# A change to a kernel

A Trainium2 kernel in raw Bass. Each change is traced through the code before it is run; then its result is given, and at the end why.

## The inputs

From the reference program:

~~~python
D_MODEL = 1024
BATCH = 1
SEQ = 256
DEPTH = 2
N_A = DEPTH // 2
N_B = DEPTH - N_A
D_FF = 2816
LRU_WIDTH = D_MODEL
LRU_BLOCKS = 4
LRU_BW = LRU_WIDTH // LRU_BLOCKS
CONV_W = 4
LRU_C = 8.0
N_HEADS = 16
HEAD_DIM = 64
D_ATTN = N_HEADS * HEAD_DIM
Q_BLOCK = 128
EPS = 1e-6
GRID_W = 64
CTX_LEN = 256
FOUR_GROUPS = 4
FOUR_GC = D_MODEL // 8
FOUR_WIDTH = FOUR_GROUPS * FOUR_GC
NA_HEADS = 8
NA_HEAD_DIM = D_MODEL // 16
NA_WIDTH = NA_HEADS * NA_HEAD_DIM
NA_WIN_ROWS = 8
NA_WIN_COLS = 16
POOL_SIZES = (2, 4, 8, 16)
POOL_GC = D_MODEL // len(POOL_SIZES)
MLP_HIDDEN = 4 * D_MODEL
N_MOD = 6
RMS_EPS = 1e-6
N_EVEN = (DEPTH + 1) // 2
N_ODD = DEPTH // 2
_drawn_inputs = setup_inputs
def setup_inputs(seed=0):
    out = dict(first_inputs(seed))
    for name, value in second_inputs(seed + 1).items():
        if name != "x":
            out[name + "_2"] = value
    return out
def setup_inputs(seed=0):
    import zlib
    import numpy as np
    out = dict(_drawn_inputs(seed))
    spreads = {}
    factors = {'ffn1_norm': 8.0,
     'mix_norm': 4.568,
     'a_b_r': 8.0,
     'a_b_i': 8.0,
     'kv_norm': 5.112,
     'k_norm': 8.0,
     'q_norm': 8.0,
     'ffn2_norm': 8.0,
     'norm1_g_2': 7.466,
     'norm2_g_2': 14.7,
     'q_norm_g_2': 24.853,
     'k_norm_g_2': 8.0,
     'rpb_2': 64.0,
     'pool_scale_2': 28.168}
    for name, (base, spread) in spreads.items():
        noise = np.random.default_rng([zlib.crc32(name.encode()), seed]).standard_normal(out[name].shape)
        drawn = base * np.exp(spread * noise) if base else spread * noise
        out[name] = __import__('jax').numpy.asarray(drawn.astype(out[name].dtype))
    for name, factor in factors.items():
        out[name] = (out[name] * factor).astype(out[name].dtype)
    return out
~~~

## The kernel

This version passes the check below. Parts that the changes do not touch are left out, as marked.

~~~python
from contextlib import ExitStack
import numpy as np
from concourse import bass, mybir
F32 = mybir.dt.float32
F32R = mybir.dt.float32r
ALU = mybir.AluOpType
ACT = mybir.ActivationFunctionType
AX_X = mybir.AxisListType.X
P = 128
D = 1024
T = 256
NC = D // P
# ... lines 13 to 16 left out
CONV = 4
# ... lines 18 to 21 left out
UNIT = 1024
RING = 8
# ... lines 24 to 33 left out
for _name, _mods in MODS_AT.items():
# ... lines 35 to 37 left out
    for _j, _m in enumerate(_mods):
# ... lines 39 to 45 left out
PHASES = [("ffn0", 0), ("rec", 8), ("gates", 12), ("wout", 8), ("ffn1", 0),
          ("k", 8), ("v", 8), ("ffn2", 0), ("q", 8), ("wo", 8), ("ffn3", 0),
          ("k2", 4), ("f2", 4), ("q2", 4), ("v2", 4), ("four", 2), ("woe", 8), ("mlp0", 0), ("pool", 2), ("mlp1", 0)]
AT = {}
_n = 0
for _name, _count in PHASES:
    AT[_name] = _n
    _n += len(ORDER[_name]) if _name in ORDER else _count
UNITS = _n
assert UNITS % RING == 0
# ... lines 56 to 59 left out
MOD_UNIT = {}
for _name, _groups in HOME.items():
    _m = [n for n, (kind, _) in enumerate(ORDER[_name]) if kind == "mod"]
    for _i, _p in enumerate(_m):
        MOD_UNIT[AT[_name] + _p] = (_groups[_i // 4], _i % 4)
MOD_ACC, MOD_FREE = {}, {}
for _name, _groups in HOME.items():
    for _i, _g in enumerate(_groups):
        MOD_ACC[_g] = _g % 2
        MOD_FREE[_g] = max([g + 1 for g in range(_g) if MOD_ACC[g] == MOD_ACC[_g]], default=0)
MOD_BACK = {}
# ... lines 71 to 79 stand in the diff
COL["cond"] = NC * len(SMALL)
COL["bmod"] = COL["cond"] + 2 * NC
COL["kg"] = COL["bmod"] + 2 * NMOD * NC
COL["qg"], COL["qg2"], COL["kg2"] = COL["kg"] + 1, COL["kg"] + 2, COL["kg"] + 3
NSMALL = COL["kg"] + 4
CC = {"ident": 0, "ones": 128, "tri": 256, "stick": 384, "colmask": 768}
NCONST = CC["colmask"] + HD
# ... lines 87 to 89 left out
TY = {n: NC * i for i, n in enumerate(["cond", "cond2", "negabs", "e", "den", "q", "q2", "poly", "sp4", "nsp4", "relu",
                                       "G1", "Gc", "G2", "H1", "H2", "Gp", "s", "na", "na_rest", "tok", "tok_scale", "s_third", "brh", "bih", "kcol", "kh", "kh1", "kh2", "kh3",
                                       "ky", "ky1", "ky2", "ky3"])}
OPS = {n: i for i, n in enumerate("ffn0 mix0 y ffn1 kv ffn2 mix1 att ffn3 even mixed mlp0 pool mlp1".split())}
ACC = {n: i for i, n in enumerate("ffn0 rec gate wout ffn1 k v ffn2 q wo ffn3 k2 fq2 v2 woe mlp0 pool mlp1".split())}
RD = {n: i for i, n in enumerate("ffn0 rec gate wout ffn1 k v ffn2 wo ffn3 k2 fq2 v2 woe mlp0 pool mlp1".split())}
NORMS = "start ffn0 wout ffn1 ctx ffn2 wo ffn3 woe pool".split()
NRM = {n: i for i, n in enumerate(NORMS)}
NORM_BANK = {n: 0 for n in ("start", "wout", "ctx", "wo", "ffn3", "woe", "pool")}
PE_SUMS = ["ffn3"]
POOL_SUMS = {"ctx": 0}
DVE_SUMS = {n: i for i, n in enumerate(n for n in NORMS if n not in PE_SUMS and n not in POOL_SUMS)}
ROOTS = {n: i for i, n in enumerate(n for n in NORMS if n != "ffn2")}
# ... lines 103 to 109 left out
UP_BANK = [4, 5, 7, 6] + [4 + 2 * (_j % 2) for _j in range(PLAIN, FFS)]
NA_PUMP = [AT["woe"] + _n for _n in (4, 5, 6, 7, 8, 9, 9, 10)]
GATE_UNITS = [AT["gates"] + _n for _n in (0, 1, 2, 4, 8, 9, 10, 11)]
R_UNITS = [AT["gates"] + _n for _n in (3, 6)]
I_UNITS = [AT["gates"] + _n for _n in (5, 7)]
FFN_AT = {f"ffn{_n}": _n for _n in range(4)}
STEPS = {"ffn0": 0, "ffn1": FFS, "ffn2": 2 * FFS, "ffn3": 3 * FFS, "mlp0": 4 * FFS, "mlp1": 4 * FFS + MLS}
class Signals:
    def __init__(self, sem):
# ... lines 119 to 128 left out
        self.lo_ready = sem("lo_ready")
        self.unit_used = sem("unit_used")
        self.operand_hi = sem("operand_hi")
        self.operand_ready = sem("operand_ready")
# ... lines 133 to 178 left out
        self.lru_y = sem("lru_y")
# ... lines 180 to 251 left out
def build(nc, stream, x_in, ctx_in, small, consts, late, poolmat, tab, out):
    with ExitStack() as es:
        def sb(name, cols, dt=F32):
            return es.enter_context(nc.sbuf_tensor(name, [P, cols], dt))
        raw = sb("raw", RING * UNIT)
        w_hi = sb("w_hi", RING * UNIT, F32R)
        w_lo = sb("w_lo", RING * UNIT, F32R)
# ... lines 259 to 268 left out
        buf = [sb(f"buf{n}", 2048) for n in range(5)]
        buf5 = sb("buf5", NC * (T + CONV - 1))
# ... lines 271 to 274 left out
        u_both, u_hi = u_all[:, :, 0:2 * T], u_all[:, :, T:3 * T]
        u_hif = u_t[:, :].bitcast(F32).rearrange("p (k t) -> p k t", k=NC)[:, :, T:3 * T]
        m_lo = u_all[:, :, 2 * T + 4:3 * T + 8]
        hid_hi = hid_hi_t[:, :].rearrange("p (s t) -> p s t", s=2)
        hid_lo = hid_lo_t[:, :].rearrange("p (s t) -> p s t", s=2)
        hid_hif = hid_hi_t[:, :].bitcast(F32).rearrange("p (s t) -> p s t", s=2)
        ff_hi = hid_hi_t[:, :].rearrange("p (s t) -> p s t", s=4)
        ff_lo = hid_lo_t[:, :].rearrange("p (s t) -> p s t", s=4)
# ... lines 283 to 288 stand in the diff
        mod_acc = [buf[0][:, 0:512], buf[0][:, 512:1024]]
        ctx_acc = [buf[0][:, 1024:1536], buf[0][:, 1536:2048]]
        ms, root_t = nrm[:, 0:512], nrm[:, 512:1024]
        head_rs = buf5[:, 1536:2048]
        n_att = 2 * STICK
        z_slots = [buf[3 + n // 2][:, (n % 2) * n_att:(n % 2 + 1) * n_att] for n in range(4)]
        sp_slots = [buf5[:, 0:n_att], buf5[:, n_att:2 * n_att], nrm[:, 0:n_att]]
        q_tok = [[buf[0][:, 1024:1536], buf[0][:, 1536:2048]], [buf5[:, 1536:2048], buf[3][:, 1536:2048]]]
        eps_ms = buf[4][:, 1536:1792]
        na_slots = [buf5[:, 0:512], buf5[:, 512:1024], nrm[:, 0:512], nrm[:, 512:1024]]
# ... lines 299 to 301 left out
        def ck(t, k=NC):
            return t[:, :].rearrange("p (k t) -> p k t", k=k)
# ... lines 304 to 315 left out
        def half(b):
            return slice(b * 512, (b + 1) * 512)
        def bank2(b):
            return psum[:, b, :].rearrange("p (k t) -> p k t", k=2)
# ... lines 320 to 323 left out
        S = Signals(sem)
        raw_landed = [sem(f"raw_landed{n}") for n in range(RING // 2)]
# ... lines 326 to 328 left out
        def _(sp):
            sp.dma_start(prm[:, :], small).then_inc(S.params_in, 16)
            def load(pair, src, i=0):
                slot = pair % (RING // 2)
                sp.dma_start(raw[:, 2 * slot * UNIT:2 * (slot + 1) * UNIT], src).then_inc(raw_landed[slot], 16)
            for pair in range(RING // 2):
# ... lines 335 to 340 left out
            with sp.Fori(1, UNITS // RING) as i:
                for slot in range(RING // 2):
                    sp.wait_ge(S.lo_ready, RING * i + 2 * slot + 2 - RING)
                    load(slot, stream[i * (RING // 2) + slot])
            sp.wait_ge(S.out_done, 4 * 16)
        @block.gpsimd
        def _(pool):
# ... lines 348 to 363 left out
            def last_unit(g):
                return max(c for c, (group, _) in MOD_UNIT.items() if group == g)
            def sum_groups(name):
                for g in HOME[name]:
                    l, at = GROUPS[g][0], 4 * GROUPS[g][1]
                    pool.wait_ge(S.lo_ready, last_unit(g) + 1)
# ... lines 370 to 377 left out
            for n, name in enumerate(NORMS):
                if name == "ffn0":
                    sum_groups("ffn0")
                if name == "ctx":
                    pool.wait_ge(S.acc_ready, 4 * ACC["wout"] + 4)
                    pool.dma_start(buf[3][:, :], ctx_in).then_inc(S.ctx_in, 16)
                    sum_groups("ffn1")
                if name == "woe":
# ... lines 386 to 388 left out
                    pool.dma_start(buf5[:, 0:NLATE], late).then_inc(S.late_in, 16)
# ... lines 390 to 393 left out
                    pool.wait_ge(S.na_max, 16)
                    pool.dma_start(buf[2][:, :], poolmat).then_inc(S.poolmat_in, 16)
                    sum_groups("mlp0")
                if name in POOL_SUMS:
                    sum_squares(n)
        @block.scalar
        def _(act):
# ... lines 401 to 411 stand in the diff
                sc.activation(w_hi[:, u], raw[:, u], ACT.Copy).then_inc(S.hi_ready, 1)
            def pump_to(last):
                while nxt[0] <= min(last, UNITS - 1):
                    split_hi(nxt[0])
                    nxt[0] += 1
            def pump_one(last):
                if nxt[0] <= min(last, UNITS - 1):
# ... lines 419 to 433 left out
            def gain_operand(gain, name, norm=True, early=0, t0=0):
                for b in range(4):
                    x_updated(name, b)
                    for k in (2 * b, 2 * b + 1):
                        sc.activation(u_hi[:, k, t0:t0 + T], x[:, k, :], ACT.Identity, scale=col(gain, k))\
                          .then_inc(S.operand_hi, 1)
# ... lines 440 to 450 left out
            def normed_operand(n, shift):
                for k in range(NC):
                    act.wait_ge(S.full_ready, NC * n + k + 1)
                    sc.activation(u_hi[:, k, 0:T], ck(buf[3])[:, k, :], ACT.Identity, bias=shift(k))\
                      .then_inc(S.operand_hi, 1)
            def swiglu(name):
# ... lines 457 to 466 left out
                for j in range(FFS - 2):
                    hidden(j, unit_at(name, "down", j) if j >= 2 else 0)
                    pump_to(c0 + RING + j if j < 2 else unit_at(name, "down", j))
# ... lines 470 to 475 left out
            def context_hi(k):
                act.wait_ge(S.ctx_full, k + 1)
                sc.activation(u_hi[:, k, T:2 * T], ck(buf[3])[:, k, :], ACT.Identity, bias=part(0, 0, k, 1))\
# ... lines 479 to 482 left out
            def mlp_hi(name, gain, b):
                x_updated(name, b)
                for k in (2 * b, 2 * b + 1):
                    sc.activation(u_hi[:, k, 0:T], x[:, k, :], ACT.Identity, scale=ty(gain, k)).then_inc(S.operand_hi, 1)
# ... lines 487 to 489 left out
            def sqrelu(name):
# ... lines 491 to 493 left out
                def pumped(j):
                    return min(unit_at(name, "up", j + 1) + 1 + RING + int(name == "mlp0" and j < MLS - 3), last - 1 - 2 * (j == MLS - 2)) if j + 1 < MLS else last - 1
# ... lines 496 to 508 left out
                for j in range(MLS):
                    hidden(j)
                    if j == 0:
                        pump_to(c0 + RING)
                    elif j == 1:
                        pump_to(c0 + 5 + RING)
# ... lines 515 to 519 left out
            def first_hi(b):
                x_updated("start", b)
                for k in (2 * b, 2 * b + 1):
                    sc.activation(u_hi[:, k, 0:T], x[:, k, :], ACT.Identity, scale=col("ffn1_0", k))\
                      .then_inc(S.operand_hi, 1)
# ... lines 525 to 541 left out
            pump_to(AT["gates"] + 6)
            xc = ck(buf[0])
# ... lines 544 to 550 left out
            r, ig, tn = ck(buf[2]), ck(buf[3]), ck(buf[4])
# ... lines 552 to 555 left out
            def r_gate(n):
# ... lines 557 to 559 left out
                for k in (2 * n, 2 * n + 1):
                    sc.activation(r[:, k, :], bank2(n)[:, k % 2, :], ACT.Tanh, bias=ty("brh", k), scale=0.5).then_inc(S.r_read, 1)
            def i_gate(n):
                act.wait_ge(S.i_ready, n + 1)
                for k in (2 * n, 2 * n + 1):
                    sc.activation(ig[:, k, :], bank2(n)[:, k % 2, :], ACT.Tanh, bias=ty("bih", k), scale=0.5).then_inc(S.i_read, 1)
# ... lines 566 to 574 left out
                    sc.activation(r[:, k, :], r[:, k, :], ACT.Exp, bias=ty("nsp4", k), scale=ty("nsp4", k)).then_inc(S.lru_decay, 1)
            def mult_root(b):
                act.wait_ge(S.lru_m2, b + 1)
                sc.activation(buf[4][:, half(b)], buf[4][:, half(b)], ACT.Sqrt).then_inc(S.lru_sqrt, 1)
            def gelu(b):
                act.wait_ge(S.acc_read, 4 * RD["gate"] + b + 1)
                sc.activation(buf[1][:, half(b)], buf[1][:, half(b)], ACT.Gelu_apprx_tanh).then_inc(S.gelu_done, 1)
# ... lines 582 to 588 stand in the diff
            pump_to(AT["gates"] + 8)
            sc.preload_act_table_set("exp_and_others")
            r_gate(0)
            r_tanh(0)
            xc_hi(2)
            pump_to(AT["gates"] + 9)
            r_gate(1)
            decay(0)
            xc_hi(3)
            i_gate(0)
            r_gate(2)
            pump_to(AT["gates"] + 10)
            i_gate(1)
            r_gate(3)
            r_tanh(1)
# ... lines 604 to 630 stand in the diff
            pump_to(AT["ffn1"] + AHEAD - 1)
            gain_operand("ffn2_0", "wout", early=AT["ffn1"] + 8)
            swiglu("ffn1")
            gain_operand("kv", "ffn1", early=AT["k"] + AHEAD, t0=T)
            gain_operand("ffn1_1", "ffn1", norm=False)
            pump_to(AT["v"] + 4)
            act.wait_ge(S.ms_psum, NRM["ffn1"] + 1)
            for b in range(4):
# ... lines 639 to 699 left out
            def attended_hi(g):
                act.wait_ge(S.o_ready, g + 1)
                sc.activation(u_hi[:, g, 0:T], psum[:, 5, T:2 * T], ACT.Copy).then_inc(S.operand_hi, 1)
# ... lines 703 to 754 left out
            def four_hi(g):
                act.wait_ge(S.dft3, g + 1)
                sc.activation(u_hi[:, g, 0:T], psum[:, 7, 0:T], ACT.Copy).then_inc(S.operand_hi, 1)
# ... lines 758 to 781 left out
            pt = [buf[0][:, 0:1024], buf5[:, 1024:2048]]
# ... lines 783 to 793 left out
            def na_hi(m):
                act.wait_ge(S.na_o, m + 1)
                sc.activation(u_hi[:, 4 + m, 0:T], bank2(7)[:, m % 2, :], ACT.Copy).then_inc(S.operand_hi, 1)
# ... lines 797 to 846 left out
        def _(dve):
            ve = nc.vector
            nxt = [0]
            chain = [0]
            def link(ins):
                chain[0] += 1
                ins.then_inc(S.dve_chain, 1)
                dve.wait_ge(S.dve_chain, chain[0])
            def split_lo(c):
# ... lines 856 to 863 stand in the diff
                c = ty("cond", 2 * k + which)
                if k == 0:
                    return ve.tensor_scalar(acc, w, c, None, ALU.mult)
                return ve.scalar_tensor_tensor(acc, w, c, acc, ALU.mult, ALU.add)
            def mac_done(ins):
                macs[0] += 1
                ins.then_inc(S.mod_mac, 1)
            def modulate(c, g, q):
                dve.wait_ge(raw_landed[(c % RING) // 2], 16 * (c // RING + 1))
# ... lines 873 to 882 left out
                w = [raw[:, (c % RING) * UNIT + kk * 512:(c % RING) * UNIT + (kk + 1) * 512] for kk in range(2)]
                if q:
                    dve.wait_ge(S.lo_ready, c - MOD_BACK[c] + 1)
                mac_done(accumulate(acc, w[0], 2 * q, 0))
                first = macs[0]
                if ctx:
                    mac_done(accumulate(ctx_acc[n], w[0], 2 * q, 1))
                dve.wait_ge(S.mod_mac, first)
                ins = accumulate(acc, w[1], 2 * q + 1, 0)
                if ctx:
                    mac_done(ins)
                    dve.wait_ge(S.mod_mac, first + 1)
                    ins = accumulate(ctx_acc[n], w[1], 2 * q + 1, 1)
                ins.then_inc(S.lo_ready, 1)
            def pump_to(last):
                while nxt[0] <= min(last, UNITS - 1):
                    split_lo(nxt[0])
                    nxt[0] += 1
# ... lines 901 to 921 left out
            def update_x(name, coef=None, banks=range(4)):
                for b in banks:
# ... lines 924 to 927 left out
                    else:
                        for k in (2 * b, 2 * b + 1):
                            ins = ve.scalar_tensor_tensor(x[:, k, :], bank2(b)[:, k % 2, :], coef(k), x[:, k, :],
                                                          ALU.mult, ALU.add)
                    ins.then_inc(S.acc_read, 1)
            def gain_operand_lo(op, gain, first=0, end=NC):
                for k in range(first, end):
                    dve.wait_ge(S.operand_hi, NC * OPS[op] + k + 1)
                    ve.scalar_tensor_tensor(u_lo(k), x[:, k, :], col(gain, k), u_hif[:, k, 0:T],
                                            ALU.mult, ALU.subtract).then_inc(S.operand_ready, 1)
# ... lines 938 to 944 left out
            def update_and_operand(name, op, gain, coef, t0=0):
                for b in range(5):
# ... lines 947 to 950 left out
                    if b:
                        for k in (2 * b - 2, 2 * b - 1):
                            dve.wait_ge(S.operand_hi, NC * OPS[op] + k + 1)
                            ve.scalar_tensor_tensor(u_lo(k, t0), x[:, k, :], col(gain, k),
                                                    u_hif[:, k, t0:t0 + T], ALU.mult, ALU.subtract)\
                              .then_inc(S.operand_ready, 1)
                        add_squares(name, b - 1)
            def update_first(name, op, gain, coef, t0=0):
# ... lines 959 to 962 left out
                def low(b):
                    for k in (2 * b, 2 * b + 1):
                        dve.wait_ge(S.operand_hi, NC * OPS[op] + k + 1)
                        ve.scalar_tensor_tensor(u_lo(k, t0), x[:, k, :], col(gain, k), u_hif[:, k, t0:t0 + T], ALU.mult, ALU.subtract)\
                          .then_inc(S.operand_ready, 1)
# ... lines 968 to 976 left out
            def shift_operand(l):
                dve.wait_ge(S.shift_hi, l + 1)
                ve.tensor_tensor(m_lo[:, :, T:TS], part(l, 3).unsqueeze(2).broadcast_to([P, NC, 2]),
                                 u_hif[:, :, T:TS], ALU.subtract).then_inc(S.shift_lo, 1)
            def mlp_operand(op, gain, b):
                for k in (2 * b, 2 * b + 1):
                    dve.wait_ge(S.operand_hi, NC * OPS[op] + k + 1)
                    ve.scalar_tensor_tensor(m_lo[:, k, 0:T], x[:, k, :], ty(gain, k), u_hif[:, k, 0:T],
                                            ALU.mult, ALU.subtract).then_inc(S.operand_ready, 1)
            def normed_operand(op, gain, shift):
                v = ck(buf[3])
                for b in range(5):
# ... lines 989 to 992 left out
                    if b:
                        for k in (2 * b - 2, 2 * b - 1):
                            dve.wait_ge(S.operand_hi, NC * OPS[op] + k + 1)
                            ve.scalar_tensor_tensor(u_lo(k), v[:, k, :], shift(k), u_hif[:, k, 0:T],
                                                    ALU.add, ALU.subtract).then_inc(S.operand_ready, 1)
# ... lines 998 to 1011 left out
            def swiglu(name):
                c0, h0 = AT[name], STEPS[name]
                def hidden(j, between=0):
                    dve.wait_ge(S.up_ready, h0 + j + 1)
                    b, both = UP_BANK[j], t2.rearrange("p (k t) -> p k t", k=2)
                    if j < PLAIN:
                        ve.tensor_tensor(both, bank2(b), over2(rstd[:, :]), ALU.mult).then_inc(S.up_scaled, 1)
# ... lines 1019 to 1029 left out
                    ve.tensor_tensor(ff_lo[:, j % 4, :], h32[:, 0:T], ff_hif[:, j % 4, :], ALU.subtract)\
                      .then_inc(S.hid_ready, 1)
                for j in range(FFS - 2):
                    hidden(j, unit_at(name, "down", j) - 1 if j >= 3 else 0)
                    pump_to(c0 + RING + j if j < 2 else unit_at(name, "down", j) - 1)
# ... lines 1035 to 1040 left out
            def context_operand(k):
                cx = ck(buf[3])
# ... lines 1043 to 1045 left out
                if k:
                    dve.wait_ge(S.ctx_hi, k)
                    ve.scalar_tensor_tensor(u_lo(k - 1, T), cx[:, k - 1, :], part(0, 0, k - 1, 1),
                                            u_hif[:, k - 1, T:2 * T], ALU.add, ALU.subtract).then_inc(S.ctx_lo, 1)
# ... lines 1050 to 1056 left out
            def sqrelu(name):
# ... lines 1058 to 1060 left out
                def pumped(j):
                    return min(unit_at(name, "up", j + 1) + 1 + RING, last - 1 - 2 * (j == MLS - 2)) if j + 1 < MLS else last - 1
# ... lines 1063 to 1067 left out
                def hidden(j):
# ... lines 1069 to 1083 left out
                    ve.tensor_tensor(hid_lo[:, par, :], h32, hid_hif[:, par, :], ALU.subtract).then_inc(S.hid_ready, 1)
                for j in range(MLS):
                    hidden(j)
                    if j == 0:
                        scaled(2, third, "s_third", 2)
                        pump_to(c0 + RING)
                    elif j == 1:
                        pump_to(c0 + 5 + RING)
                    else:
                        pump_to(pumped(j))
                    if name == "mlp0" and j == 5:
                        dve.wait_ge(S.pool_shift_hi, 1)
                        ve.tensor_tensor(m_lo[:, :, TS:TS + 2], part(1, 0).unsqueeze(2).broadcast_to([P, NC, 2]),
                                         u_hif[:, :, TS:TS + 2], ALU.subtract).then_inc(S.pool_shift_lo, 1)
# ... lines 1098 to 1120 left out
            pump_to(AT["gates"] + 6)
            for b in range(4):
                acc_ready("rec", b)
                ve.tensor_tensor(pad[:, 2 * b:2 * b + 2, CONV - 1:], bank2(b), over2(rstd[:, :]), ALU.mult)\
                  .then_inc(S.acc_read, 1)
            xc = ck(buf[0])
            def xc_lo(b):
                dve.wait_ge(S.xc_hi, b + 1)
                ve.tensor_tensor(u_lo(slice(2 * b, 2 * b + 2), T), xc[:, 2 * b:2 * b + 2, :],
                                 u_hif[:, 2 * b:2 * b + 2, T:2 * T], ALU.subtract).then_inc(S.xc_lo, 1)
            for b in range(4):
# ... lines 1132 to 1141 left out
                if b:
                    pump_to(AT["gates"] + 6 + b)
# ... lines 1144 to 1154 left out
            def read_gate(b):
                acc_ready("gate", b)
                ve.tensor_tensor(ck(buf[1])[:, 2 * b:2 * b + 2, :], bank2(4 + b), over2(rstd[:, :]), ALU.mult)\
                  .then_inc(S.acc_read, 1)
            a, hs = ck(buf[2]), ck(buf[0])
            def recur(b):
                dve.wait_ge(S.lru_sqrt, b + 1)
                link(ve.scalar_tensor_tensor(buf[3][:, half(b)], buf[3][:, half(b)], 0.5, buf[4][:, half(b)], ALU.mult, ALU.mult))
                for k in (2 * b, 2 * b + 1):
                    ins = ve.tensor_tensor_scan(hs[:, k, :], a[:, k, :], ck(buf[3])[:, k, :], 0.0, ALU.mult, ALU.add)
                link(ins)
            def y_full(b):
                dve.wait_ge(S.gelu_done, b + 1)
                ve.tensor_tensor(buf[1][:, half(b)], buf[0][:, half(b)], buf[1][:, half(b)], ALU.mult)\
                  .then_inc(S.lru_y, 1)
# ... lines 1170 to 1204 stand in the diff
            y_lo(3)
            pump_to(AT["ffn1"] + 3)
            update_and_operand("wout", "ffn1", "ffn2_0", 1.0)
            pump_to(AT["ffn1"] + 7)
            rms("wout")
            swiglu("ffn1")
            update_first("ffn1", "kv", "kv", 0.5, T)
# ... lines 1212 to 1301 left out
            def weight_argument(g):
                dve.wait_ge(S.cum_ready, g + 1)
                z = by_head(z_slots[g % 4])
                ve.tensor_tensor(z[:, :, 0:T], z[:, :, 0:T], bank2(4), ALU.subtract)
                ve.tensor_tensor(z[:, :, T:STICK], z[:, :, T:STICK], bank2(5)[:, 0, :].rearrange("p (h c) -> p h c", h=2),
                                 ALU.subtract).then_inc(S.w_arg, 1)
            def attended_lo(g):
                dve.wait_ge(S.operand_hi, NC * OPS["att"] + g + 1)
                ve.tensor_tensor(u_lo(g), psum[:, 5, T:2 * T], u_hif[:, g, 0:T], ALU.subtract)\
                  .then_inc(S.operand_ready, 1)
# ... lines 1312 to 1380 left out
            def mixed_lo(g):
                dve.wait_ge(S.mixed_hi, g + 1)
                ve.tensor_tensor(hid_lo[:, g % 2, 0:T], psum[:, 6, 0:T], hid_hif[:, g % 2, 0:T], ALU.subtract)\
                  .then_inc(S.mixed_lo, 1)
            def four_lo(g):
                dve.wait_ge(S.operand_hi, NC * OPS["mixed"] + g + 1)
                ve.tensor_tensor(u_lo(g), psum[:, 7, 0:T], u_hif[:, g, 0:T], ALU.subtract)\
                  .then_inc(S.operand_ready, 1)
# ... lines 1389 to 1410 left out
            def na_scores(i):
# ... lines 1412 to 1420 left out
                ve.tensor_tensor_reduce(na_slots[i % 4].rearrange("p (k t) -> p k t", k=2), bank2(4 + hh), bias,
# ... lines 1422 to 1428 left out
            def na_lo(m):
                dve.wait_ge(S.operand_hi, NC * OPS["mixed"] + 4 + m + 1)
                ve.tensor_tensor(u_lo(4 + m), bank2(7)[:, m % 2, :], u_hif[:, 4 + m, 0:T],
                                 ALU.subtract).then_inc(S.operand_ready, 1)
# ... lines 1433 to 1489 left out
            def scale_z(g):
                dve.wait_ge(S.shift_copied, g // 2 + 1)
                for qt in range(2):
                    ins = ve.scalar_tensor_tensor(ck(buf[3])[:, 2 * g + qt, :], bank2(4 + g)[:, qt, :], tok_scale[:, qt:qt + 1],
# ... lines 1494 to 1520 left out
        def _(pe):
            te = nc.tensor
            def unit_ready(c, i=0):
                pe.wait_ge(S.lo_ready, RING * i + c + 1)
            def operand(name, k):
                pe.wait_ge(S.operand_ready, NC * OPS[name] + k + 1)
            def read(name, b):
                pe.wait_ge(S.acc_read, 4 * RD[name] + b + 1)
            def norm_sum(name):
                n = NRM[name]
                if name in PE_SUMS:
                    for k in range(NC):
                        pe.wait_ge(S.sq_ready, 4 * n + k // 2 + 1)
                        ins = te.matmul(psum[:, NORM_BANK.get(name, 7), 0:T], ones, buf[4][:, k * T:(k + 1) * T], start=k == 0,
# ... lines 1535 to 1545 left out
                te.matmul(psum[:, NORM_BANK.get(name, 7), 0:T], ones, buf[4][:, 0:T], start=True, stop=True)\
                  .then_inc(S.ms_psum, 1)
            def product(dst, c, at, hi, lo, first, last, begins=None):
                w = slice((c % RING) * UNIT + at, (c % RING) * UNIT + at + P)
                ins = te.matmul(dst, w_hi[:, w], hi, start=first, stop=False, skip_group_check=True)
# ... lines 1551 to 1554 left out
                te.matmul(dst, w_hi[:, w], lo, start=False, stop=False, skip_group_check=True)
                return te.matmul(dst, w_lo[:, w], hi, start=False, stop=last, skip_group_check=True)
            begun = [-1]
            def all_k(c, i, dst, w=T):
                unit_ready(c, i)
# ... lines 1560 to 1562 left out
            def by_chunk(c, op, dsts, done, w=T, shared=True, between=None):
                unit_ready(c + len(dsts) - 1)
# ... lines 1565 to 1575 left out
            def one_k(c, i, hi, lo, b0, first, last, free=None):
                unit_ready(c, i)
                for n in range(NC):
                    if free and n % 2 == 0:
                        free(n // 2)
                    ins = product(bank2(b0 + n // 2)[:, n % 2, :], c, n * P, hi, lo, first and n % 2 == 0, last)
# ... lines 1582 to 1584 left out
            def project(name, op, b0, free=None, hooks={}, first=0, end=NC, unit0=None):
                for k in range(first, end):
                    operand(op, k)
                    one_k((AT[name] if unit0 is None else unit0) + k - first, 0, u_hi[:, k, 0:T], u_lo(k), b0, k == 0, k == NC - 1,
                          free if k == 0 else None)
                    if k in hooks:
                        hooks[k]()
            def diagonal_block(c, n, b0, t0, done, begins=None):
                if n % 2 == 0:
                    unit_ready(c)
                for kk in range(2):
                    for mo in range(2):
                        k = 2 * n + kk
                        ins = product(bank2(b0 + n)[:, mo, :], c, ((n % 2) * 4 + kk * 2 + mo) * P,
# ... lines 1599 to 1601 left out
            def up(c, i, j, bank, h0):
                if not isinstance(j, int) or j > 2:
                    pe.wait_ge(S.up_scaled, h0 + j - 1)
                all_k(c, i, bank2(bank)[:, 0, :])
                all_k(c + 1, i, bank2(bank)[:, 1, :]).then_inc(S.up_ready, 1)
            def wide_hi(c, i, bank):
                at = (c % RING) * UNIT
                pe.wait_ge(S.hi_ready, (RING - 2) * i + SPLIT[c])
                for k in range(NC):
                    ins = te.matmul(bank2(bank), w_hi[:, at + k * P:at + (k + 1) * P], u_both[:, k, :], start=k == 0, stop=False,
                                    skip_group_check=True)
                    if k == 0:
                        first = ins
                return first
            def wide_lo(c, i, bank):
                at = (c % RING) * UNIT
                unit_ready(c, i)
                for k in range(NC):
                    ins = te.matmul(bank2(bank)[:, 1, :], w_lo[:, at + k * P:at + (k + 1) * P], u_hi[:, k, 0:T], start=False,
                                    stop=k == NC - 1, skip_group_check=True)
                    if k == 0:
                        first = ins
                return first, ins
            def wide_up(c, i, j, bank, h0, a0):
# ... lines 1626 to 1632 left out
                first, last = wide_lo(c + 1, i, bank + 1)
                first.then_inc(S.unit_used, 1)
                last.then_inc(S.up_ready, 1)
                begun[0] = c + 1
            def swiglu(name, norm, free=lambda: None):
                c0, h0, a0 = AT[name], STEPS[name], FFN_AT[name] * (FFS - PLAIN)
                def down(j, slot, c, i=0, first=False, last=False):
                    pe.wait_ge(S.hid_ready, h0 + j + 1)
                    one_k(c, i, ff_hi[:, slot, :], ff_lo[:, slot, :], 0, first, last)
                first = [bank2(UP_BANK[j])[:, n, :] for j in range(2) for n in range(2)]
                if name == "ffn0":
                    by_chunk(c0, name, first[:1], S.up_ready)
                    all_k(c0 + 1, 0, first[1]).then_inc(S.up_ready, 1)
                    up(c0 + 2, 0, 1, UP_BANK[1], h0)
                else:
                    by_chunk(c0, name, first, S.up_ready)
# ... lines 1649 to 1653 left out
                down(0, 0, unit_at(name, "down", 0), first=True)
# ... lines 1655 to 1665 left out
            def sqrelu(name, norm, between=None):
# ... lines 1667 to 1673 left out
                def down(j, first=False, last=False):
                    c, par = unit_at(name, "down", j), j % 2
                    pe.wait_ge(S.hid_ready, h0 + j + 1)
                    for n in range(2):
                        ins = one_k(c + n, 0, hid_hi[:, par, n * T:(n + 1) * T], hid_lo[:, par, n * T:(n + 1) * T], 0,
                                    first and n == 0, last and n == 1, third_read if first and n == 0 else None)
                    if first:
# ... lines 1681 to 1690 left out
                down(0, first=True)
# ... lines 1692 to 1697 left out
            project("rec", "mix0", 0, lambda b: read("ffn0", b), hooks={2: lambda: norm_sum("ffn0")})
            pe.wait_ge(S.ms_ready, NRM["ffn0"] + 1)
            def gate_chunk(k, done):
                unit_ready(GATE_UNITS[k])
                for n in range(NC):
                    ins = product(bank2(4 + n // 2)[:, n % 2, :], GATE_UNITS[k], n * P, u_hi[:, k, 0:T], u_lo(k),
# ... lines 1704 to 1726 left out
            gate_chunk(5, 2)
            unit_ready(GATE_UNITS[7])
            for n in range(NC):
                for k in (6, 7):
                    ins = product(bank2(4 + n // 2)[:, n % 2, :], GATE_UNITS[k], n * P, u_hi[:, k, 0:T], u_lo(k),
                                  False, k == NC - 1, begins=int(n == (0 if k == 6 else NC - 1)))
                if n % 2:
# ... lines 1734 to 1740 stand in the diff
                ins = te.matmul(dst, u_hi[:, k, t], w_hi[:, w], start=first, stop=False)
                if begun[0] != c:
                    ins.then_inc(S.unit_used, 1)
                    begun[0] = c
                te.matmul(dst, u_hi[:, k, t], w_lo[:, w], start=False, stop=False)
                return te.matmul(dst, u_lo(k, t.start, t.stop), w_hi[:, w], start=False, stop=last)
            def project_tokens(name, b0, free, hooks):
                for k in range(NC):
                    operand("kv", k)
                    unit_ready(AT[name] + k)
# ... lines 1751 to 1758 left out
            def scale_columns():
                pe.wait_ge(S.kv_scale, 1)
                for m, src in enumerate((rstd[:, 0:P], rstd[:, P:T], ms[:, 0:P], ms[:, P:T])):
                    ins = te.matmul(psum[:, 7, KCOL + 2 * m:KCOL + 2 * m + 2], src, ident[:, 0:2], start=m == 0, stop=True,
                                    skip_group_check=True)
                ins.then_inc(S.k_cols, 1)
            def turn_keys():
                for b in range(4):
                    read("k", 2 if b < 2 else 3)
                    for m in range(4):
                        chunk, tt = 2 * b + m // 2, m % 2
                        ins = te.transpose(psum[:, b, m * P:(m + 1) * P], buf[0][:, tt * D + chunk * P:tt * D + (chunk + 1) * P],
# ... lines 1771 to 1777 left out
            def q_unit(u, kks=(0, 1)):
                h, c = u // 4, AT["q"] + u
                unit_ready(c)
# ... lines 1781 to 1786 left out
            def turn_queries(h):
                for b in range(2):
                    pe.wait_ge(S.q_scaled, 2 * h + 2)
                    for m in range(4):
                        chunk, tt = 2 * b + m // 2, m % 2
                        ins = te.transpose(psum[:, 2 * h + b, m * P:(m + 1) * P], q_tok[h][tt][:, chunk * P:(chunk + 1) * P],
# ... lines 1793 to 1799 left out
            for tt in range(2):
                ins = te.matmul(psum[:, 7, KCOL + 2 * tt:KCOL + 2 * tt + 2], eps_ms[:, tt * P:(tt + 1) * P], ident[:, 0:2],
                                start=tt == 0, stop=True, skip_group_check=True)
# ... lines 1803 to 1807 left out
            qt_, kt_ = ck(buf[0]), ck(buf[1])
            def scores(g):
# ... lines 1810 to 1812 left out
                for h in range(2):
                    p0 = HD * h
                    te.matmul(psum[:, 6 + h, 0:T], kt_[p0:p0 + HD, g, 0:P], qt_[p0:p0 + HD, g, :], start=True, stop=True)
                for h in range(2):
                    p0 = HD * h
                    ins = te.matmul(psum[:, 6 + h, T:STICK], kt_[p0:p0 + HD, g, P:T], qt_[p0:p0 + HD, g, P:T],
                                    start=True, stop=True)
                ins.then_inc(S.z_ready, 1)
            def sums_after(g):
# ... lines 1822 to 1825 left out
                te.matmul(bank2(4), tri, s[:, :, 0:T], start=True, stop=False, skip_group_check=True)
                te.matmul(bank2(4)[:, :, P:T], ones, s[:, :, T:STICK], start=False, stop=True, skip_group_check=True)
                if g:
                    operand("att", g - 1)
                te.matmul(psum[:, 5, 0:T].rearrange("p (h c) -> p h c", h=2), tri, s[:, :, T:STICK], start=True, stop=True,
                          skip_group_check=True).then_inc(S.cum_ready, 1)
            def attend(g):
                pe.wait_ge(S.w_ready, g + 1)
                for part_, (v0, at, end) in enumerate(((0, 0, T), (D, T, STICK))):
                    for h in range(2):
                        p0, f = HD * h, (2 * g + h) * HD
                        w = z_slots[g % 4][:, h * STICK + at:h * STICK + end]
                        ins = te.matmul(psum[p0:p0 + HD, 5, T + part_ * P:2 * T], buf[2][:, v0 + f:v0 + f + HD], w,
                                        start=part_ == 0, stop=part_ == 1, skip_group_check=True)
                ins.then_inc(S.o_ready, 1)
            def out_products(k, blocks):
                c = AT["wo"] + k
                unit_ready(c)
                for n in blocks:
                    ins = product(bank2(n // 2)[:, n % 2, :], c, n * P, u_hi[:, k, 0:T], u_lo(k),
# ... lines 1846 to 1875 left out
            unit_ready(AT["k2"] + 3)
            for tt in range(2):
                for k in range(NC):
                    at = ((AT["k2"] + k // 2) % RING) * UNIT + (k % 2) * 512
                    w, t, dst = slice(at, at + 512), slice(T + tt * P, T + (tt + 1) * P), psum[:, 4 + tt, :]
                    te.matmul(dst, u_hi[:, k, t], w_hi[:, w], start=k == 0, stop=False)
                    te.matmul(dst, u_hi[:, k, t], w_lo[:, w], start=False, stop=False)
                    ins = te.matmul(dst, u_lo(k, t.start, t.stop), w_hi[:, w], start=False, stop=k == NC - 1)
# ... lines 1884 to 1892 left out
            def turn_keys2():
                read("k2", 3)
                for m in range(4):
                    for j in range(4):
                        at = (j + 2) % 4 * P
                        ins = te.transpose(psum[:, 4 + m, at:at + P], buf[4][:, j * 512 + m * P:j * 512 + (m + 1) * P], ident)
                    ins.then_inc(S.k2_turned, 1)
            def turn_queries2():
                pe.wait_ge(S.q2_scaled, 2)
                pe.wait_ge(S.dft1_out, 4)
                for b in range(2):
                    for m in range(4):
                        chunk, tt = 2 * b + m // 2, m % 2
                        at = 1024 + tt * 512 + chunk * P
                        ins = te.transpose(psum[:, 4 + b, m * P:(m + 1) * P], buf[0][:, at:at + P], ident)
                    ins.then_inc(S.q2_turned, 1)
            dftc = buf5[:, 1024:1024 + 2 * P]
            def token_dft(g):
# ... lines 1911 to 1916 left out
                for qt in range(2):
                    at = qt * 512
                    ins = te.matmul(psum[:, 4 + g % 2, :], buf[4][:, at + g * P:at + (g + 1) * P],
                                    buf5[:, at:at + 512], start=qt == 0, stop=qt == 1)
                ins.then_inc(S.dft1, 1)
            def channel_dft(g):
# ... lines 1923 to 1926 left out
                te.matmul(psum[:, 6, 0:T], dftc[:, 0:P], ab[:, 0:T], start=True, stop=False)
                te.matmul(psum[:, 6, 0:T], dftc[:, P:2 * P], ab[:, T:2 * T], start=False, stop=True)\
                  .then_inc(S.dft2, 1)
            def group_product(g):
# ... lines 1931 to 1934 left out
                unit_ready(c)
                product(psum[:, 7, 0:T], c, (g % 2) * P, hid_hi[:, g % 2, 0:T], hid_lo[:, g % 2, 0:T], True, True, begins=0)\
                  .then_inc(S.dft3, 1)
            q2, k2 = ck(buf[0])[:, 4:8, :], ck(buf[1], 4)
            def na_scores(p):
# ... lines 1940 to 1944 left out
                for hh in range(2):
                    p0 = HD * hh
                    ins = te.matmul(psum[:, 4 + hh, :], q2[p0:p0 + HD, m, qt * P:(qt + 1) * P], k2[p0:p0 + HD, m, :],
# ... lines 1948 to 1950 left out
            for k in range(NC):
                c = AT["f2"] + k // 2
                if k % 2 == 0:
                    unit_ready(c)
# ... lines 1955 to 1960 left out
            for k in range(NC):
                c = AT["q2"] + k // 2
                if k % 2 == 0:
                    unit_ready(c)
# ... lines 1965 to 1971 left out
            for k in range(NC):
                c = AT["v2"] + k // 2
                if k % 2 == 0:
                    unit_ready(c)
# ... lines 1976 to 2000 left out
            vt = ck(buf[3], 4)
            pt = [buf[0][:, 0:1024], buf5[:, 1024:2048]]
            def na_turn(i):
# ... lines 2004 to 2009 left out
                for kt in range(4):
                    ins = te.transpose(psum[:, 6, kt * P:(kt + 1) * P], s[:, kt * P:(kt + 1) * P], ident)
                ins.then_inc(S.na_t, 1)
            def na_attend(m):
# ... lines 2014 to 2016 left out
                for kt in range(4):
                    for hh in range(2):
                        p0, f = HD * hh, (2 * m + hh) * HD
                        w = pt[hh].rearrange("p (k q) -> p k q", k=4)
                        ins = te.matmul(bank2(7)[p0:p0 + HD, m % 2, :], vt[:, kt, f:f + HD], w[:, kt, :],
                                        start=kt == 0, stop=kt == 3, skip_group_check=True)
                ins.then_inc(S.na_o, 1)
            def mix_products(k, blocks):
                operand("mixed", k)
                c = AT["woe"] + k
                unit_ready(c)
                for n in blocks:
# ... lines 2029 to 2033 left out
                    ins = product(bank2(n // 2)[:, n % 2, :], c, n * P, u_hi[:, k, 0:T], u_lo(k),
# ... lines 2035 to 2051 left out
            def pool_block(dst, g, at, hi, lo, first):
                c = AT["pool"] + g // 2
                w = slice((c % RING) * UNIT + ((g % 2) * 4 + at * 2) * P, (c % RING) * UNIT + ((g % 2) * 4 + at * 2 + 2) * P)
                ins = te.matmul(dst, hi, w_hi[:, w], start=first, stop=False, skip_group_check=True)
                te.matmul(dst, lo, w_hi[:, w], start=False, stop=False, skip_group_check=True)
                return ins, te.matmul(dst, hi, w_lo[:, w], start=False, stop=at == 1, skip_group_check=True)
            def pool_channels(g):
                if g % 2 == 0:
                    unit_ready(AT["pool"] + g // 2)
                for kk in range(2):
                    k = 2 * g + kk
                    operand("pool", k)
                    for qt in range(2):
                        t = slice(qt * P, (qt + 1) * P)
                        ins, _ = pool_block(bank2(4 + g)[:, qt, :], g, kk, u_hi[:, k, t], m_lo[:, k, t], kk == 0 and qt == 0)
                        if g == 0 and kk == 0 and qt == 0:
                            ins.then_inc(S.unit_used, 1)
            def pool_shift(g):
                for kk in range(2):
                    k = 2 * g + kk
                    hi, lo = (u[:, k, TS:TS + 1].broadcast_to([P, P]) for u in (u_hi, m_lo))
                    ins, end = pool_block(bank2(2 + g // 2)[:, g % 2, :], g, kk, hi, lo, kk == 0 and g % 2 == 0)
# ... lines 2074 to 2077 left out
            def token_sums():
                pe.wait_ge(S.tok_ssq, 1)
                for qt in range(2):
                    ins = te.matmul(psum[:, 0, 2 * qt:2 * qt + 2], buf[4][:, qt * P:(qt + 1) * P], ones[:, 0:2], start=qt == 0, stop=True,
                                    skip_group_check=True)
                ins.then_inc(S.tok_psum, 1)
            def pool_tokens(g):
# ... lines 2085 to 2088 left out
                for mo in range(2):
                    for qt in range(2):
                        lo, hi = (P - reach, T) if qt else (0, P + reach)
                        ins = te.matmul(bank2(g)[:, mo, lo:hi], ck(buf[3])[:, 2 * g + qt, mo * P:(mo + 1) * P],
                                        buf[2][:, (4 * qt + g) * T + lo:(4 * qt + g) * T + hi],
                                        start=mo == 0 and qt == 0, stop=qt == 1, skip_group_check=True)
# ... lines 2095 to 2108 left out
def weight_stream(w):
    units = np.zeros((UNITS, P, UNIT), np.float32)
# ... lines 2111 to 2114 left out
    def blocks(m):
        return m.reshape(2, 2, 2, P, 2, P).transpose(0, 3, 1, 2, 4, 5).reshape(2, P, UNIT)
    def halves(m):
        return m.reshape(4, 2, P, 512).transpose(0, 2, 1, 3).reshape(4, P, UNIT)
    mods = w["w_mod_2"].reshape(2, 4, 2, P, 12, 4, P).transpose(0, 4, 1, 3, 2, 6, 5).reshape(-1, P, UNIT)
    for f, (w13, w2) in enumerate([("ffn1_w13", "ffn1_w2"), ("ffn2_w13", "ffn2_w2")] * 2):
# ... lines 2121 to 2126 left out
    for c, (g, q) in MOD_UNIT.items():
        units[c] = mods[48 * GROUPS[g][0] + 4 * GROUPS[g][1] + q]
    for m, name in enumerate(["mlp0", "mlp1"]):
# ... lines 2130 to 2139 left out
    whole = {"rec": a_in[:, D:], "wout": w["a_w_out"][0], "k": w_kv[:, :D], "v": w_kv[:, D:],
             "wo": w["b_w_o"][0], "woe": w["w_out_even_2"][0]}
    for name, m in whole.items():
# ... lines 2143 to 2152 left out
    return units.reshape(UNITS // 2, 2, P, UNIT).transpose(0, 2, 1, 3).reshape(UNITS // 2, P, 2 * UNIT)
def by_feature(v):
    return v.reshape(NC, P).T
def small_params(w):
# ... lines 2157 to 2161 left out
    for n, v in enumerate(vectors):
# ... lines 2163 to 2227 left out
~~~

## The check

Each version is built for the chip and then run in the instruction-level simulator with its race detector on. The run must end, and the outputs must be finite and agree with the reference within bounds. A version can fail by a data race, a semaphore race, a deadlock, NaN or inf, wrong values, a read of memory that it has not written, or a refusal by the build. The simulator fills memory that was never written with NaN and refuses most reads of bytes that still belong to an earlier tile.

## Change 1, to the kernel above

~~~diff
--- before.py
+++ after.py
@@ -71,9 +71,10 @@
 for _c, (_g, _q) in MOD_UNIT.items():
     if _q:
         MOD_BACK[_c] = _c - max(c for c in MOD_UNIT if c < _c)
+WHOLE = (AT["wout"], AT["wout"] + 1)
 SPLIT = []
 for _c in range(UNITS):
-    SPLIT.append((SPLIT[-1] if SPLIT else 0) + (_c not in MOD_UNIT))
+    SPLIT.append((SPLIT[-1] if SPLIT else 0) + (_c not in MOD_UNIT and _c not in WHOLE))
 SMALL = ["ffn1_0", "ffn1_1", "mix_0", "mix_1", "kv", "ffn2_0", "ffn2_1", "n1_0", "n1_1", "n2_0", "n2_1",
          "cw0", "cw1", "cw2", "cw3", "cb", "br", "bi", "lam", "pscale"]
 COL = {n: NC * i for i, n in enumerate(SMALL)}
@@ -283,6 +284,7 @@
         ff_hif = hid_hi_t[:, :].bitcast(F32).rearrange("p (s t) -> p s t", s=4)
         mod = mod_t[:, :].rearrange("p (l c j) -> p l j c", l=2, c=2)
         pad = buf5[:, :].rearrange("p (k t) -> p k t", k=NC)
+        whole = [buf5[:, 0:UNIT], buf5[:, UNIT:2 * UNIT]]
         t2, sil, h32 = buf5[:, 0:512], buf5[:, 512:768], buf5[:, 768:1280]
         third = buf[4][:, 0:512]
         low_sums = buf5[:, 1024:1536].rearrange("p (k t) -> p k t", k=2)
@@ -401,11 +403,11 @@
             sc = nc.scalar
             nxt = [0]
             def split_hi(c):
-                if c in MOD_UNIT:
+                if c in MOD_UNIT or c in WHOLE:
                     return
                 slot = c % RING
                 act.wait_ge(raw_landed[slot // 2], 16 * (c // RING + 1))
-                before = [n for n in range(c - RING, -1, -RING) if n not in MOD_UNIT]
+                before = [n for n in range(c - RING, -1, -RING) if n not in MOD_UNIT and n not in WHOLE]
                 if before:
                     act.wait_ge(S.unit_used, SPLIT[before[0]] + 1)
                 u = slice(slot * UNIT, (slot + 1) * UNIT)
@@ -582,7 +584,7 @@
             def y_hi(b):
                 act.wait_ge(S.lru_y, b + 1)
                 sc.activation(u_hi[:, 2 * b:2 * b + 2, 0:T], ck(buf[1])[:, 2 * b:2 * b + 2, :], ACT.Copy)\
-                  .then_inc(S.operand_hi, 2)
+                  .then_inc(S.operand_hi, 4 if b == 1 else 2)
             xc_hi(0)
             pump_to(AT["gates"] + 7)
             xc_hi(1)
@@ -604,27 +606,22 @@
             i_gate(2)
             decay(1)
             r_tanh(2)
+            pump_to(AT["gates"] + 11)
             i_gate(3)
-            pump_to(AT["gates"] + 11)
             decay(2)
             r_tanh(3)
             decay(3)
             sc.preload_act_table_set("sqrt_and_others")
-            mult_root(0)
-            mult_root(1)
+            for b in range(4):
+                mult_root(b)
             gelu(0)
-            pump_to(AT["wout"])
-            y_hi(0)
             gelu(1)
-            pump_to(AT["wout"] + 1)
-            mult_root(2)
-            mult_root(3)
             pump_to(AT["wout"] + 2)
             y_hi(1)
             gelu(2)
+            pump_to(AT["wout"] + 3)
             gelu(3)
-            pump_to(AT["wout"] + 3)
-            pump_to(AT["wout"] + 5)
+            pump_to(AT["wout"] + 4)
             y_hi(2)
             pump_to(AT["wout"] + 6)
             y_hi(3)
@@ -856,8 +853,12 @@
                 if c in MOD_UNIT:
                     modulate(c, *MOD_UNIT[c])
                     return
+                u = slice((c % RING) * UNIT, (c % RING + 1) * UNIT)
+                if c in WHOLE:
+                    dve.wait_ge(raw_landed[c % RING // 2], 16 * (c // RING + 1))
+                    ve.tensor_copy(whole[c - WHOLE[0]], raw[:, u]).then_inc(S.lo_ready, 1)
+                    return
                 dve.wait_ge(S.hi_ready, SPLIT[c])
-                u = slice((c % RING) * UNIT, (c % RING + 1) * UNIT)
                 ve.tensor_tensor(w_lo[:, u], raw[:, u], w_hi[:, u].bitcast(F32), ALU.subtract).then_inc(S.lo_ready, 1)
             macs = [0]
             def accumulate(acc, w, k, which):
@@ -1170,35 +1171,33 @@
             def y_lo(b):
                 dve.wait_ge(S.operand_hi, NC * OPS["y"] + 2 * b + 2)
                 ve.tensor_tensor(u_lo(slice(2 * b, 2 * b + 2)), ck(buf[1])[:, 2 * b:2 * b + 2, :],
-                                 u_hif[:, 2 * b:2 * b + 2, 0:T], ALU.subtract).then_inc(S.operand_ready, 2)
+                                 u_hif[:, 2 * b:2 * b + 2, 0:T], ALU.subtract).then_inc(S.operand_ready, 4 if b == 1 else 2)
             pump_to(AT["gates"] + 10)
             mixed_in(0)
             mult_square(0)
             mixed_in(1)
             mult_square(1)
-            pump_to(AT["gates"] + 11)
+            pump_to(AT["wout"] + 1)
             mixed_in(2)
             mixed_in(3)
             mult_square(2)
             mult_square(3)
             read_gate(0)
             recur(0)
+            y_full(0)
             read_gate(1)
-            y_full(0)
-            pump_to(AT["wout"])
-            y_lo(0)
-            pump_to(AT["wout"] + 1)
             recur(1)
-            read_gate(2)
             y_full(1)
             pump_to(AT["wout"] + 2)
             y_lo(1)
+            pump_to(AT["wout"] + 3)
+            read_gate(2)
+            recur(2)
+            y_full(2)
+            pump_to(AT["wout"] + 4)
+            y_lo(2)
             read_gate(3)
-            recur(2)
-            pump_to(AT["wout"] + 3)
-            y_full(2)
             recur(3)
-            y_lo(2)
             pump_to(AT["wout"] + 5)
             y_full(3)
             pump_to(AT["wout"] + 6)
@@ -1734,7 +1733,13 @@
                     ins.then_inc(S.acc_ready, 1)
             begun[0] = GATE_UNITS[NC - 1]
             pe.wait_ge(S.i_read, NC)
-            project("wout", "y", 0)
+            pe.wait_ge(S.lru_y, 1)
+            for k, c in enumerate(WHOLE):
+                unit_ready(c)
+                for n in range(NC):
+                    ins = te.matmul(bank2(n // 2)[:, n % 2, :], whole[k][:, n * P:(n + 1) * P], ck(buf[1])[:, k, :],
+                                    start=k == 0 and n % 2 == 0, stop=False, skip_group_check=True)
+            project("wout", "y", 0, first=2, unit0=AT["wout"] + 2)
             swiglu("ffn1", "wout")
             def token_product(dst, c, at, k, tt, first, last, t0=0):
                 w, t = slice((c % RING) * UNIT + at, (c % RING) * UNIT + at + 512), slice(t0 + tt * P, t0 + (tt + 1) * P)
~~~

### Trace

1. The hunks, in order.
   - `WHOLE` names the first two wout units and takes them out of `SPLIT`.
   - `whole` is two 1024-column fp32 views of `buf5`.
   - `split_hi` skips WHOLE units, also in `before`.
   - `y_hi(1)` increments `operand_hi` by 4.
   - The ACT sequence is reordered: four roots, gelu 0 and 1, and new places for the wout pumps.
   - `split_lo` copies a WHOLE unit from `raw` to `whole` and increments `lo_ready`.
   - `y_lo(1)` increments `operand_ready` by 4.
   - The DVE sequence is reordered.
   - PE multiplies `whole` by `buf[1]` into banks 0-3, then runs `project` from k=2 at unit wout+2.

2. Counts of `operand_hi` and `operand_ready` for "y". Do they still total 8? `y_hi(0)` is gone; b=1 adds 4, b=2 adds 2 and b=3 adds 2, which makes 8. `y_lo(1)` waits for base+4, which `y_hi(1)` supplies. PE's `operand("y", 2)` waits for base+3 and is met at base+4. Later bases are unchanged.

3. `unit_used` and `SPLIT`. The WHOLE matmuls increment nothing, and `SPLIT` does not count them. With wout = gates+12, unit wout+7 reuses the slot of gates+11 and waits for `SPLIT[gates+11] + 1`, the first matmul of wout+2. `begun[0]` is gates+11 before `project`, so the first new unit that PE would signal is wout+2. Unit wout+8 looks past wout to gates+4, the last unit in that `w_hi` slot. The counts agree.

4. `whole` in `buf5`. It takes columns 0-2047 of 8*259 = 2072. The earlier owner is `pad`. Could the copy overwrite `pad` before the convolution reads it? The copies come after `mixed_in(1)` and `mult_square(1)`. The gate inputs on ACT and PE come from `xc`, which is the convolution's output, so the convolution has finished by then. Some lines of the convolution are left out. The next printed owners, `t2`, `sil` and `h32`, come in `swiglu("ffn1")`, after `up_ready`, and PE issues those products after the WHOLE matmuls. The Trainium skill's tensor-engine page says matmuls start and complete in program order, so that reuse is closed.

5. The PE operands. `whole[k]` and `ck(buf[1])[:, k, :]` are both fp32 in SBUF, 128 by 128 and 128 by 256, and the output lies within one bank half. `start` is set at k=0 on even n, once per bank, and the odd half finds its bits cleared. `project(first=2)` passes first=False, so it accumulates. `unit_ready(c)` orders the copy, `S.lru_y` >= 1 orders `y_full(0)`, and `i_read` >= 8 frees banks 0-3. `y_full(1)` writes the next half of `buf[1]`, disjoint from k=0 and 1.

6. `u_hi` at k=2,3 is overwritten by `y_hi(1)`. Has the gate product finished with it? `y_full(1)` follows `read_gate(1)`, which needs bank 5 of "gate" complete. That is signalled in the final loop over chunks 6 and 7, after chunks 2 and 3. This is closed by `acc_ready("gate", b)`.

7. The first part of the ACT/DVE schedule. ACT now pumps gates+11 before `i_gate(3)`; DVE waits for it in `pump_to(AT["wout"] + 1)` before `mixed_in(2)`. The ACT split of gates+11 comes earlier than before and needs only `raw_landed` and PE starts. The WHOLE copies need only `raw_landed`. DVE then runs `mixed_in(2)`, `mixed_in(3)`, `mult_square(2)` and `mult_square(3)` with no need of a root or gelu, so all four `mult_root` calls on ACT can be met. `read_gate(0)` feeds `gelu(0)`, which feeds `y_full(0)`; then `read_gate(1)` feeds `gelu(1)`, which feeds `y_full(1)`. No cycle so far.

8. Unit wout+2. ACT runs `pump_to(AT["wout"] + 2)` after `gelu(1)`. DVE waits for `hi_ready` of that unit after `y_full(1)`, then `y_lo(1)` waits for `y_hi(1)`, which needs `lru_y` >= 2, already given. Both engines pass. On ACT `nxt[0]` is now wout+3.

9. Unit wout+3. After the change the ACT order is `y_hi(1)`, `gelu(2)`, `pump_to(AT["wout"] + 3)`, `gelu(3)`. The DVE order is `y_lo(1)`, `pump_to(AT["wout"] + 3)`, `read_gate(2)`. Can each get past its next wait?
   - ACT in `gelu(2)`: `act.wait_ge(S.acc_read, 4 * RD["gate"] + b + 1)` is base+3.
   - DVE has executed `read_gate(0)` and `read_gate(1)`, so `acc_read` stands at base+2. The third increment is in `read_gate(2)`, behind the pump.
   - DVE in `split_lo(wout+3)`: the unit is neither in `MOD_UNIT` (wout is a plain phase of 8 units, and mod units come only from `ORDER` phases) nor in `WHOLE` (wout and wout+1), so it executes `dve.wait_ge(S.hi_ready, SPLIT[c])`.
   - `hi_ready` stands at `SPLIT[wout+2]` = `SPLIT[wout+3]` - 1. The missing increment is in ACT's `split_hi(wout+3)`, behind `gelu(2)`.

10. Might another line supply either count? `acc_read` for "gate" is incremented in `read_gate` alone in the printed lines, and `hi_ready` in `split_hi` alone. The calls between are printed in full in the diff context, with no other pump on ACT before `gelu(2)`. The old code had `read_gate(2)` before `y_full(1)` and `pump_to(AT["wout"] + 2)`, ahead of the wout+3 pump, so `gelu(2)` was fed. The move removes that order. ACT waits for DVE and DVE for ACT.

11. Unit wout+4 has the same shape: DVE pumps it before `read_gate(3)`, while ACT pumps it after `gelu(3)`, which needs `read_gate(3)`. This would be a second cycle, never reached. PE meanwhile waits at `operand("y", k)` or `unit_ready` of wout+3 and can help neither engine.

12. Weighing. The accumulation, the aliasing of `buf5` and the counters hold on the printed lines. The crossed waits of step 9 depend on no timing: every schedule should come to ACT stopped in `gelu(2)` and DVE stopped in `split_lo(wout+3)`. The expected first failure is a deadlock.

Verdict before the run: it deadlocks (chance of passing: 2 in 100).

### Result

The version deadlocked.

~~~text
DeadlockException: Deadlock detected!
simulate(): machine quiescent with 46 timeline(s) still parked — deadlock:
  core 0 I-141: parked on SemWait { wait: SyncWait { sync_type: semaphore, id: 114, ant_name: Some("acc_ready"), wait_mode: sem_ge_imm, wait_value: Some(16), wait_reg: None }, receive_overhead_ns: 8 }
  core 0 I-16255: parked on SemWait { wait: SyncWait { sync_type: semaphore, id: 110, ant_name: Some("lo_ready"), wait_mode: sem_ge_reg, wait_value: None, wait_reg: Some("SP_tmp_67") }, receive_overhead_ns: 0 }
  core 0 I-3694: parked on SemWait { wait: SyncWait { sync_type: semaphore, id: 109, ant_name: Some("hi_ready"), wait_mode: sem_ge_imm, wait_value: Some(88), wait_reg: None }, receive_overhead_ns: 7 }
  core 0 I-780: parked on SemWait { wait: SyncWait { sync_type: semaphore, id: 115, ant_name: Some("acc_read"), wait_mode: sem_ge_imm, wait_value: Some(11), wait_reg: None }, receive_overhead_ns: 8 }
  core 0 I-8139: parked on SemWait { wait: SyncWait { sync_type: semaphore, id: 110, ant_name: Some("lo_ready"), wait_mode: sem_ge_imm, wait_value: Some(106), wait_reg: None }, receive_overhead_ns: 29 }
[cut]
~~~

## Trying a fix

Step 9 found it. `acc_read` at 11 is ACT in `gelu(2)` (4*2+2+1), and `hi_ready` at 88 is DVE before wout+3. The moved `read_gate(2)` must precede that pump. Step 11's pair needs `read_gate(3)` before wout+4, which also precedes `y_lo(2)`; moving only ACT's pumps would leave that wait crossed.

~~~diff
--- before.py
+++ after.py
@@ -1191,11 +1191,11 @@
             pump_to(AT["wout"] + 2)
             y_lo(1)
+            read_gate(2)
             pump_to(AT["wout"] + 3)
-            read_gate(2)
             recur(2)
             y_full(2)
+            read_gate(3)
             pump_to(AT["wout"] + 4)
             y_lo(2)
-            read_gate(3)
             recur(3)
             pump_to(AT["wout"] + 5)
~~~

`gelu(2)` and `gelu(3)` are now fed before DVE waits for wout+3 and wout+4. `y_hi(2)` has `lru_y` at 3, and wout+5 and wout+6 follow without a crossed wait. Counts stay equal and each gate bank goes to its own half of `buf[1]`. What remains is a fault hidden behind the stop: the reuse of `buf5`, whose convolution lines are partly left out, or the fp32 products. A pass is likely. Chance of passing: 83 in 100.

The patched version passed the check.

The pass confirms that moving `read_gate(2)` and `read_gate(3)` ahead of the pumps cures the stop; it was not run on a chip. The hunks were not tested apart. "must precede that pump" and "needs `read_gate(3)` before wout+4" are too strong: reordering ACT, with `y_hi(2)` also ahead of `gelu(3)`, would serve. Only the late places of the two reads are given up; `WHOLE` stays.

## Why change 1 failed

Each engine runs its stream in order, so two engines stop for good when each waits for an increment that stands behind the other engine's wait. It is enough that one of the two increments comes ahead of its engine's wait: in the patched version ACT's split of wout+3 is still behind `gelu(2)`, but `read_gate(2)` is ahead of DVE's pump. Before the change, `read_gate(2)` and `read_gate(3)` preceded DVE's wout+3 pump.

A chip would hang too (not run): each increment follows its own engine's blocked wait in program order, and the Trainium skill's page on hangs lists an unsatisfiable set of semaphore waits as a cause.

The trace in hindsight. The forecast was right, and step 9 decided it. Step 11 placed PE at `operand` or `unit_ready` of wout+3; the parked `lo_ready` wait fits the second.

Step 11's second crossing, at wout+4, is in the failing version but was never reached. The patched version does not have it. Step 4 rested partly on left-out convolution lines. The stop does not test all the operand and counter checks of steps 2 to 6. The patched version keeps those lines and passed.

To carry over. When a change reorders two engines' in-order streams that feed each other through two semaphores, list for each unit pump and each read the wait and the increment on both engines, and check that the two increments are not both behind the other engine's wait. Do this for every later pair as well, since the first stop hides a second crossing.
